# A change to a kernel

A Trainium2 kernel in raw Bass. Each change is traced through the code before it is run; then its result is given, and at the end why.

## The inputs

From the reference program:

~~~python
D_MODEL = 1024
BATCH = 1
SEQ = 256
DEPTH = 1
SSD_INNER = D_MODEL
SSD_HEAD_DIM = 64
SSD_HEADS = SSD_INNER // SSD_HEAD_DIM
SSD_GROUPS = 4
SSD_STATE = 128
SSD_CHUNK = 128
SSD_CONV = 4
SSD_BC = SSD_GROUPS * SSD_STATE
SSD_CONV_CH = SSD_INNER + 2 * SSD_BC
DT_MIN = 0.001
DT_MAX = 0.1
ATT_HEAD_DIM = 64
ATT_HEADS = D_MODEL // 128
ATT_INNER = ATT_HEADS * ATT_HEAD_DIM
Q_BLOCK = 128
N_GROUPS = 4
EXPERTS_PER_GROUP = 4
N_EXPERTS = N_GROUPS * EXPERTS_PER_GROUP
TOP_K = 2
EXPERT_FF = D_MODEL // 2
IN_SIZES = (SSD_INNER, SSD_CONV_CH, SSD_HEADS, ATT_INNER, ATT_INNER, ATT_INNER, ATT_HEADS, D_MODEL, D_MODEL)
N_IN = sum(IN_SIZES)
N_MOD = 6
DEEPNORM_ALPHA = (2 * DEPTH) ** 0.25
DEEPNORM_BETA = (8 * DEPTH) ** -0.25
LN_EPS = 1e-5
DEPTH_2 = 2
HEAD_DIM = 64
ROPE_THETA = 10000.0
NORM_EPS = 1e-6
QUERY_BLOCK = 128
N_MEM = 256
SWA_HEADS = 8
SWA_KV_HEADS = 2
SWA_WINDOW = 128
NSA_HEADS = 8
NSA_KV_GROUPS = 2
NSA_CMP_BLOCK = 32
NSA_CMP_STRIDE = 16
NSA_SEL_BLOCK = 64
def setup_inputs(seed=0):
    out = dict(first_inputs(seed))
    for name, value in second_inputs(seed + 1).items():
        if name != "x":
            out[name + "_2"] = value
    return out
def setup_inputs(seed=0):
    import zlib
    import numpy as np
    out = dict(_drawn_inputs(seed))
    spreads = {}
    factors = {'b_mod': 3.553,
     'conv_b': 5.441,
     'd_skip': 3.688,
     'ssd_norm_w': 4.55,
     'b_router_group': 6.046,
     'b_router_expert': 8.0,
     'swa_sinks_2': 3.651,
     'nsa_pe_k_2': 8.0,
     'mla_q_norm_2': 3.851,
     'norm_xattn_2': 3.464}
    for name, (base, spread) in spreads.items():
        noise = np.random.default_rng([zlib.crc32(name.encode()), seed]).standard_normal(out[name].shape)
        drawn = base * np.exp(spread * noise) if base else spread * noise
        out[name] = jnp.asarray(drawn.astype(out[name].dtype))
    for name, factor in factors.items():
        out[name] = (out[name] * factor).astype(out[name].dtype)
    return out
~~~

## The kernel

This version passes the check below. Parts that the changes do not touch are left out, as marked.

~~~python
from contextlib import ExitStack
import numpy as np
import concourse.bass as bass
from concourse import mybir
F32 = mybir.dt.float32
I32 = mybir.dt.int32
ALU = mybir.AluOpType
ACT = mybir.ActivationFunctionType
AX_X = mybir.AxisListType.X
P = 128
SEQ = 256
TB = SEQ // P
D = 1024
KD = D // P
HALF = 512
# ... lines 16 to 23 left out
OFF_Z, OFF_XBC, OFF_DT, OFF_Q, OFF_K, OFF_V, OFF_F, OFF_GS, OFF_GA = (
    int(v) for v in np.cumsum([0, D, CONV_TILES * P, SSD_HEADS, 512, 512, 512, FOX_HEADS, D]))
N_GROUPS, PER_GROUP = 4, 4
# ... lines 27 to 32 stand in the diff
CMP_BLOCK, CMP_STRIDE = 32, 16
N_CMP = (SEQ - CMP_BLOCK) // CMP_STRIDE + 1
CMP = N_CMP + 1
MLA_Q, MLA_KV, MLA_QK, MLA_ROPE = 384, 256, 96, 32
XH, XD = 4, 128
D_FF = 2816
KFF = D_FF // P
# ... lines 40 to 42 left out
IN_AT = [C_AQ, C_AK, C_BQ, C_KC, C_KW, (C_KW + C_G) // 2, C_G]
SLOTS = 3
SLOT = KD * HALF
# ... lines 46 to 54 stand in the diff
        uses = self.uses[self.part]
        assert name not in uses, name
        uses.append(name)
        return self.start[self.part] + rnd * self.per[self.part] + len(uses) - 1
    def end(self, rounds):
        n = len(self.uses[self.part])
        assert rounds == 1 or n == self.per[self.part], (self.part, n, self.per[self.part])
        self.total += rounds * n
    def nth(self, part, name, rnd=0):
        return self.start[part] + rnd * self.per[part] + self.uses[part].index(name) + 1
class Steps:
    def __init__(self, eng, sem):
        self.eng, self.sem, self.base, self.n, self.rnd, self.per = eng, sem, 0, 0, 0, 0
    def begin(self, rnd, per):
        self.n, self.rnd, self.per = 0, rnd, per
    def done(self, ins):
        ins.then_inc(self.sem, 1)
        self.n += 1
    def settle(self):
        self.eng.wait_ge(self.sem, self.base + self.rnd * self.per + self.n)
    def end(self, rounds=1):
        assert rounds == 1 or self.n == self.per, (self.n, self.per)
        self.base += rounds * self.n
        self.n, self.rnd, self.per = 0, 0, 0
class Named:
    def __init__(self, sem, **parts):
        self.sem, self.parts, self.start, total = sem, {}, {}, 0
        for part, (rounds, names) in parts.items():
            self.parts[part], self.start[part] = names, total
            total += rounds * len(names)
        self.total = total
    def at(self, part, name, rnd=0):
        names = self.parts[part]
        return self.start[part] + rnd * len(names) + names.index(name) + 1
# ... lines 89 to 95 stand in the diff
                + [f"gu{i}" for i in range(KFF // 2)] + [f"fd{i}" for i in range(6)])
FOX_STEPS = [("fox", pp, qb) for pp in range(2) for qb in range(TB)]
# ... lines 98 to 109 left out
ROUND = float(1.5 * 2 ** 23)
TURN = (6.28125, float(np.float32(2 * np.pi - 6.28125) // 2 ** -21 * 2 ** -21))
TURN = (*TURN, float(np.float32(2 * np.pi - TURN[0] - TURN[1])))
# ... lines 113 to 120 stand in the diff
        per = [0] * SLOTS
        for j, name in enumerate(names):
            per[(at + j) % SLOTS] += 16 * PIECES.get(name, 1) * (name != "unused")
        seen = [0] * SLOTS
        for j, name in enumerate(names):
            s = (at + j) % SLOTS
            seen[s] += 16 * PIECES.get(name, 1) * (name != "unused")
            place[part, name] = (s, landed[s] + seen[s], per[s])
        landed = [a + rounds * b for a, b in zip(landed, per)]
# ... lines 130 to 136 stand in the diff
    with ExitStack() as ctx, nc.allow_non_contiguous_dma(reason="small vectors turned onto partitions"):
        def sb(name, shape, dt=F32):
            return ctx.enter_context(nc.sbuf_tensor(name, shape, dt))
        def sem(name):
            return ctx.enter_context(nc.semaphore(name))
        ring = sb("ring", [P, SLOTS, SLOT])
        x_rows = sb("x_rows", [P, TB, D])
        h_rows = sb("h_rows", [P, TB, D])
        h_t = sb("h_t", [P, KD, SEQ])
        ident = sb("ident", [P, P])
        tri = sb("tri", [P, SEQ])
# ... lines 148 to 168 left out
        route_b = sb("route_b", [P, N_GROUPS + N_EXPERTS])
        rt = sb("rt", [P, TB, N_GROUPS + N_EXPERTS])
        rt_s = sb("rt_s", [P, 24, TB, PER_GROUP])
# ... lines 172 to 177 stand in the diff
        var_in = sb("var_in", [P, TB])
        rstd = sb("rstd", [P, TB])
# ... lines 180 to 193 left out
        def view(at, *shape):
            n = int(np.prod(shape))
            assert at + n <= ARENA, (at, shape)
            v = arena[:, at:at + n]
            if len(shape) == 2:
                v = v.rearrange("p (a b) -> p a b", b=shape[1])
            elif len(shape) == 3:
                v = v.rearrange("p (a b c) -> p a b c", b=shape[1], c=shape[2])
            return v
        at = 0
        mod = view(at, 6, D)
        xs = view(at, TB, SSD_HEADS, SSD_P)
        at += 6 * D
# ... lines 207 to 215 stand in the diff
        conv_tanh = view(at, CONV_TILES, SEQ)
        decay = view(at, TB * SSD_GROUPS, SSD_R, P)
# ... lines 218 to 221 left out
        resid = view(at, TB, D)
# ... lines 223 to 239 left out
        at = 0
# ... lines 241 to 278 left out
        at = S_AT + 3072
# ... lines 280 to 283 left out
        def bank(name, first, n):
            ap = ctx.enter_context(nc.psum_tensor(f"ps_{name}", [P, n * HALF], F32))
            return Bank(ap, sem(f"{name}_full"), sem(f"{name}_free"))
        G0, G1 = bank("g0", 0, 1), bank("g1", 1, 1)
# ... lines 288 to 293 stand in the diff
        consts = sem("consts")
        stored = sem("stored")
# ... lines 296 to 299 left out
        sums_exp, forget_ready = sem("sums_exp"), sem("forget_ready")
        seg_exp, seg_cut, decay_ready = sem("seg_exp"), sem("seg_cut"), sem("decay_ready")
# ... lines 302 to 307 stand in the diff
        squares = Named(sem("squares"), first=(1, ["gy"]), layer=(LAYERS, norms), last=(1, ["out"]))
        var_ready = Named(sem("var_ready"), first=(1, ["h", "gy", "ln1", "h2"]), mid=(1, ["ln2"]), layer=(LAYERS, norms), last=(1, ["out"]))
        rstd_ready = Named(sem("rstd_ready"), first=(1, ["h", "gy", "ln1", "h2"]), mid=(1, ["ln2"]), layer=(LAYERS, norms), last=(1, ["out"]))
# ... lines 311 to 313 left out
        masked = Named(sem("scores_masked"), first=(1, [step_tag(s) for s in FOX_STEPS]), layer=(LAYERS, [step_tag(s) for s in LAYER_STEPS]))
        probs = Named(sem("probs_ready"), first=(1, [step_tag(s) for s in FOX_STEPS]), layer=(LAYERS, [step_tag(s) for s in LAYER_STEPS]))
# ... lines 316 to 320 left out
        used = {}
        def chunk(eng, part, name, rnd=0):
            slot, count, per = PLACE[part, name]
            eng.wait_ge(landed[slot], count + rnd * per)
            return ring[:, slot, :]
        def keys(w, k, n):
            return w[:, 0:k * n].rearrange("p (k n) -> p k n", n=n)
        block = ctx.enter_context(nc.Block())
        @block.tensor
        def _(pe):
            def claim(b, name, rnd=0):
                v = b.turn(name, rnd)
# ... lines 333 to 339 stand in the diff
                for n, b in BANKS.items():
                    b.end(rounds)
            def turned(part, tag, n, rnd=0):
# ... lines 343 to 377 left out
            def score_step(part, step, q, kk, rnd=0):
                kind, pp, qb = step
# ... lines 380 to 382 left out
                for i in range(4):
                    half, pr = divmod(i, 2)
# ... lines 385 to 440 left out
            pe.wait_ge(rows.sem, rows.at("first", "h"))
# ... lines 442 to 467 left out
            for r in range(4):
                tb, half = divmod(r, 2)
# ... lines 470 to 496 left out
            for c in range(TB):
# ... lines 498 to 504 left out
                ins.then_inc(PT.full, 1)
# ... lines 506 to 510 left out
            pe.wait_ge(rows.sem, rows.at("first", "gy"))
# ... lines 512 to 515 left out
            pe.wait_ge(rows.sem, rows.at("first", "mg"))
            turn_rows("mg", [lambda tb, k=k: gate_att[:, tb, k * P:(k + 1) * P] for k in range(KD)])
            turned("first", "mg", 4)
            for name in ["o0", "o1"]:
                product_rows("first", name, name, h_t, keys(chunk(pe, "first", name), KD, HALF), KD, 0, HALF)
            pe.wait_ge(rows.sem, rows.at("first", "h2"))
            turn_rows("h2", [lambda tb, k=k: h_rows[:, tb, k * P:(k + 1) * P] for k in range(KD)])
# ... lines 523 to 559 stand in the diff
                pe.wait_ge(in_layer, 16 * 11 + l * (16 * 11))
                pe.transpose(X.ap[:, 0:G_END], stage[0:G_END, :], ident[0:G_END, 0:G_END]).then_inc(X.full, 1)
                pe.wait_ge(rows.sem, rows.at("layer", "mix", l))
# ... lines 563 to 570 left out
                pe.wait_ge(rows.sem, rows.at("layer", "lat", l))
# ... lines 572 to 582 left out
                pe.wait_ge(rows.sem, rows.at("layer", "twice", l))
                turn_rows("nsc", [pair(kc_twice, 0, i) for i in range(4)], l)
                pe.wait_ge(rows.sem, rows.at("layer", "swa", l))
# ... lines 586 to 589 left out
                pe.wait_ge(rows.sem, rows.at("layer", "nsa", l))
# ... lines 591 to 595 left out
                pe.wait_ge(rows.sem, rows.at("layer", "blk", l))
# ... lines 597 to 602 left out
                pe.wait_ge(rows.sem, rows.at("layer", "hcv", l))
# ... lines 604 to 621 left out
                    pe.wait_ge(probs.sem, probs.at("layer", tag, l))
# ... lines 623 to 633 left out
                pe.wait_ge(rows.sem, rows.at("layer", "mk", l))
# ... lines 635 to 640 left out
                        pe.wait_ge(rows.sem, rows.at("layer", "ob", l))
# ... lines 642 to 646 left out
                pe.wait_ge(rows.sem, rows.at("layer", "merged", l))
# ... lines 648 to 651 left out
                pe.wait_ge(rows.sem, rows.at("layer", "mem", l))
# ... lines 653 to 656 left out
                pe.wait_ge(rows.sem, rows.at("layer", "xattn", l))
# ... lines 658 to 667 left out
                pe.wait_ge(rows.sem, rows.at("layer", "ffn", l))
# ... lines 669 to 674 left out
                for c in range(6):
                    w = keys(chunk(pe, "layer", f"fd{c}", l), KF, D)
                    for k in range(4 * c, min(4 * c + 4, KFF)):
                        if k % 2 == 0:
                            pe.wait_ge(G1.free, G1.nth("layer", f"gu{k // 2}", l))
# ... lines 680 to 691 left out
        def _(sync):
            last = [None] * SLOTS
# ... lines 694 to 702 stand in the diff
                    if name == "dtf":
                        return [cols(t["w_in"][0], OFF_DT, SSD_HEADS), cols(t["w_in"][0], OFF_F, FOX_HEADS)]
# ... lines 705 to 728 left out
            def load(part, name, rnd=0):
                slot, before = PLACE[part, name][0], last[PLACE[part, name][0]]
                if before:
                    where, use = used[before[0], before[1]]
                    if isinstance(where, Bank):
                        sync.wait_ge(where.full, where.nth(before[0], use, before[2]))
                    else:
                        sync.wait_ge(where, use(before[2]))
                pieces = sources(part, name, rnd)
                if name == "cmp":
                    dst = ring[:, slot, 0:2 * 16 * HD].rearrange("p (v j n) -> p v j n", v=2, j=16)
                    dsts = [dst[:, 0], dst[:, 1]]
                elif part == "layer" and name in PAIRED:
                    dst = ring[:, slot, :].rearrange("p (k r f d) -> p k f r d", k=KD, f=2, d=HD)
                    src = pieces[0].rearrange("p k (f r d) -> p k f r d", f=2, d=HD)
                    dsts, pieces = ([v[:, k, f] for k in range(KD) for f in range(2)] for v in (dst, src))
                else:
                    n = sum(s.shape[2] for s in pieces)
                    dst = ring[:, slot, 0:pieces[0].shape[1] * n].rearrange("p (k n) -> p k n", n=n)
                    at_n = np.cumsum([0] + [s.shape[2] for s in pieces])
                    dsts = [dst[:, :, int(at_n[j]):int(at_n[j + 1])] for j in range(len(pieces))]
                for d, s in zip(dsts, pieces):
                    sync.dma_start(d, s).then_inc(landed[slot], 16)
# ... lines 752 to 765 stand in the diff
            sync.wait_ge(out_ready, 1)
            sync.dma_start(out[0].rearrange("(b p) n -> p b n", p=P), h_rows[:, :, :]).then_inc(stored, 16)
            sync.wait_ge(stored, 16)
        @block.gpsimd
        def _(pool):
# ... lines 771 to 799 left out
            pool.sem_inc(consts, 1)
# ... lines 801 to 817 left out
        def _(act):
# ... lines 819 to 872 left out
            for i in range(4):
                take("first", f"xbc{i}", lambda j, i=i: xbc_pad[:, 4 * i + 2 * j:4 * i + 2 * j + 2, CONV_K - 1:])
                if i == 0:
                    act.wait_ge(sp_abs, 1)
                    act.activation(a_log_b[:, :], a_log_b[:, :], ACT.Exp)
                    act.activation(sp[:, 1], sp[:, 1], ACT.Exp, scale=-1.0).then_inc(sp_exp, 1)
# ... lines 879 to 886 left out
            for i in range(2):
                for tb, b in enumerate(G):
                    act.wait_ge(b.full, b.nth("first", f"z{i}"))
                    act.activation(z_silu[:, tb, i * HALF:(i + 1) * HALF], b.ap[:, :], ACT.Tanh, scale=0.5).then_inc(z_tanhed, 1)
# ... lines 891 to 896 left out
            act.wait_ge(X.free, X.nth("first", "sums"))
# ... lines 898 to 900 left out
            act.activation(b_rows[:, :, :], O.ap[:, :].rearrange("p (g n) -> p g n", n=SSD_N), ACT.Copy).then_inc(O.free, 1)
# ... lines 902 to 905 left out
            act.activation(states[:, :, :], S.ap[:, :].rearrange("p (g n) -> p g n", n=SSD_R * SSD_P), ACT.Copy).then_inc(S.free, 1)
# ... lines 907 to 911 left out
            copy_turned("first", "h2", 4, lambda r: h_t[:, 2 * r:2 * r + 2, :])
            act.wait_ge(route_in, 1)
# ... lines 914 to 923 stand in the diff
                    act.dma_start(stage[lo:lo + n, :], t[name][l].rearrange("(t p) -> t p", p=P)).then_inc(in_layer, 16)
                for lo, name in ((G_PEK, "nsa_pe_k_2"), (G_PEV, "nsa_pe_v_2")):
# ... lines 926 to 929 left out
                act.wait_ge(x_ready.sem, x_ready.start["layer"] + l)
# ... lines 931 to 936 left out
                act.wait_ge(var_ready.sem, var_ready.at("layer", "qn", l))
                square_rows("layer", "kvn", lambda tb: proj[:, tb, C_KV:C_KR], lambda tb: lat[:, tb, MLA_Q:], l)
                act.activation(branch_g[:, :, :], proj[:, :, C_BG:C_QA], ACT.Tanh, scale=0.5).then_inc(bg_tanhed, 1)
# ... lines 940 to 956 left out
                act.wait_ge(X.full, X.nth("layer", "cmph", l))
                act.activation(cmp_h[:, 0:2].rearrange("p v g n -> p (v g n)"), X.ap[0:HD, 0:4 * CMP], ACT.Tanh, scale=0.5).then_inc(cmp_tanhed, 1)
                for qb in range(TB):
                    tag = f"cmp0{qb}"
                    n = masked.parts["layer"].index(tag)
                    act.wait_ge(masked.sem, masked.at("layer", tag, l))
                    act.activation(scores[:, n % 2, 0, 0:P], scores[:, n % 2, 0, 0:P], ACT.Exp, scale=-1.0).then_inc(cmp_exp, 1)
# ... lines 964 to 995 left out
        def _(dve):
            st = Steps(dve, dve_steps)
            def over(v, n):
                return v.unsqueeze(2).broadcast_to([v.shape[0], v.shape[1], n])
            def across(v, n):
                return v.unsqueeze(1).broadcast_to([v.shape[0], n, v.shape[1]])
# ... lines 1002 to 1032 left out
            def mask_step(part, step, rnd=0):
                kind, pp, qb = step
                tag, nk = step_tag(step), keys_of(step)
                n = masked.parts[part].index(tag)
                scale = {"mla": MLA_QK, "x": XD}.get(kind, HD) ** -0.5
                s4 = S.ap[:, :].rearrange("p (i n) -> p i n", n=SEQ)[:, :, 0:nk]
                dst = scores[:, n % 2, :, 0:nk]
# ... lines 1040 to 1058 left out
            def finish_step(part, step, dst, rnd=0, gate=None, width=HD):
                tag = step_tag(step)
                n = masked.parts[part].index(tag)
                total, inv = den[:, n % 2, 0:4], rden[:, n % 2, 0:4]
# ... lines 1063 to 1222 left out
            for r in range(4):
                tb, half = divmod(r, 2)
# ... lines 1225 to 1259 left out
            rms_rows("first", "gy", D, LN_EPS, lambda tb: ssd_y[:, tb, :], lambda tb: ssd_y[:, tb, :]).then_inc(rows.sem, 1)
            gain_turned("first", "gy", KD, y_turned, conv_col[:, nc_:])
            for i in range(2):
                for tb, b in enumerate(G):
                    cols = slice(i * HALF, (i + 1) * HALF)
# ... lines 1265 to 1275 left out
            for i in range(2):
                for tb, b in enumerate(G):
                    cols = slice(i * HALF, (i + 1) * HALF)
                    dve.wait_ge(b.full, b.nth("first", f"o{i}"))
                    dve.scalar_tensor_tensor(resid[:, tb, cols], b.ap[:, :], 0.5, mod[:, 2, cols], ALU.mult, ALU.mult).then_inc(b.free, 1)
# ... lines 1281 to 1287 left out
            scale_shift(h_rows[:, :, :], mod[:, 4, :], mod[:, 3, :]).then_inc(rows.sem, 1)
            for tb, b in enumerate(G):
                dve.wait_ge(b.full, b.nth("first", "route"))
                dve.tensor_tensor(rt[:, tb, :], b.ap[:, 0:N_GROUPS + N_EXPERTS], route_b[:, :], ALU.add).then_inc(b.free, 1)
            for b in G:
                dve.wait_ge(b.free, b.nth("first", "route"))
            def small(i):
                return rt_s[:, i]
            def one(i):
                return rt_s[:, i, :, 0]
            def do(ins):
                st.done(ins)
                st.settle()
# ... lines 1301 to 1307 left out
            dve.tensor_tensor(small(0), rt[:, :, 0:N_GROUPS], over(one(2), N_GROUPS), ALU.subtract).then_inc(route_in, 1)
# ... lines 1309 to 1312 left out
            for tb in range(TB):
                st.done(dve.tensor_reduce(rt_s[:, 9, tb, :], rt_m[:, tb, :].rearrange("p (g e) -> p e g", g=N_GROUPS), AX_X, ALU.add))
            st.settle()
            first_best(small(9), 10, 13)
# ... lines 1317 to 1322 stand in the diff
            do(dve.tensor_tensor(one(16), one(16), one(3), ALU.mult))
            do(dve.reciprocal(one(16), one(16)))
            do(dve.tensor_scalar(one(16), one(16), 0.5, None, ALU.mult))
            do(dve.tensor_tensor(one(17), one(16), rt_s[:, 12, :, 1], ALU.mult))
            do(dve.tensor_tensor(small(18), small(13), over(one(16), PER_GROUP), ALU.mult))
            do(dve.tensor_tensor(small(19), small(15), over(one(17), PER_GROUP), ALU.mult))
            do(dve.tensor_tensor(small(18), small(18), small(19), ALU.add))
# ... lines 1330 to 1353 stand in the diff
            with dve.Fori(0, LAYERS) as l:
                st.begin(l, LAYER_DVE_STEPS)
# ... lines 1356 to 1362 left out
                dve.wait_ge(X.full, X.nth("layer", "g_col", l))
                dve.tensor_copy(g_col[:, :], X.ap[:, 0:G_END]).then_inc(X.free, 1)
                rms_rows("layer", "mix", D, RMS_EPS, lambda tb: x_rows[:, tb, :], lambda tb: h_rows[:, tb, :], l).then_inc(rows.sem, 1)
                dve.wait_ge(X.free, X.nth("layer", "g_col", l))
# ... lines 1367 to 1392 left out
                dve.wait_ge(rows.sem, rows.at("layer", "swa", l))
# ... lines 1394 to 1401 left out
                rms_rows("layer", "kvn", MLA_KV, RMS_EPS, lambda tb: proj[:, tb, C_KV:C_KR], lambda tb: lat[:, tb, MLA_Q:], l).then_inc(rows.sem, 1)
# ... lines 1403 to 1407 left out
                dve.wait_ge(rows.sem, rows.at("layer", "nsa", l))
# ... lines 1409 to 1426 left out
                for v in range(2):
                    for half in range(2):
                        lanes = slice(HD * half, HD * half + HD)
# ... lines 1430 to 1474 left out
                for qb in range(TB):
                    dve.wait_ge(O.full, O.nth("layer", f"cmp0{qb}", l))
                    g0 = branch_g[:, qb, :].rearrange("p (h b) -> p h b", b=3)[:, :, 0]
                    dve.tensor_tensor(o_b[:, qb, :].rearrange("p (h d) -> p h d", d=HD), O.ap[:, :].rearrange("p (h d) -> p h d", d=HD),
                                      over(g0, HD), ALU.mult).then_inc(O.free, 1)
# ... lines 1480 to 1483 left out
                attention("layer", WIN_STEPS, crossed(o_b), l, branch(2), end=rows.sem)
                attention("layer", MLA_STEPS, lambda s: o_c[:, s[2], s[1] * SEQ:(s[1] + 1) * SEQ].rearrange("p (i d) -> p i d", d=HD), l)
                for j, name in enumerate("abc"):
                    for half in range(2):
                        for tb, b in enumerate(G):
                            m = merged[:, tb, half * HALF:(half + 1) * HALF]
                            g = gate_t[:, tb, j * D + half * HALF:j * D + (half + 1) * HALF]
                            dve.wait_ge(b.full, b.nth("layer", f"br{name}{half}", l))
                            dve.scalar_tensor_tensor(m if j == 0 else g, g, 1.0, b.ap[:, :], ALU.add, ALU.mult).then_inc(b.free, 1)
                            if j:
                                dve.wait_ge(b.free, b.nth("layer", f"br{name}{half}", l))
# ... lines 1495 to 1500 left out
                rms_rows("layer", "mem", D, RMS_EPS, lambda tb: mem_rows[:, tb, :], lambda tb: mem_rows[:, tb, :], l).then_inc(rows.sem, 1)
# ... lines 1502 to 1507 left out
                rms_rows("layer", "xattn", D, RMS_EPS, lambda tb: x_rows[:, tb, :], lambda tb: h_rows[:, tb, :], l).then_inc(rows.sem, 1)
                gain_turned("layer", "hx", KD, h_t, g_col[:, G_XATTN:], l)
                attention("layer", X_STEPS, lambda s: o_a[:, s[2], :].rearrange("p (i d) -> p i d", d=XD), l, None, XD)
                for half in range(2):
                    for tb, b in enumerate(G):
                        x = x_rows[:, tb, half * HALF:(half + 1) * HALF]
                        dve.wait_ge(b.full, b.nth("layer", f"xo{half}", l))
                        dve.tensor_tensor(x, b.ap[:, :], x, ALU.add).then_inc(b.free, 1)
# ... lines 1516 to 1522 stand in the diff
                    dve.tensor_tensor(ff_t[:, 2 * c:2 * c + 2, :].rearrange("p k n -> p (k n)"), ff_tmp[:, 2 + c % 2, :], G1.ap[:, :], ALU.mult)\
                        .then_inc(G1.free, 1)
# ... lines 1525 to 1530 left out
                dve.sem_inc(x_ready.sem, 1)
                st.settle()
            st.end(LAYERS)
            rms_rows("last", "out", D, RMS_EPS, lambda tb: x_rows[:, tb, :], lambda tb: h_rows[:, tb, :]).then_inc(last_rows, 1)
            dve.wait_ge(last_rows, 1)
            dve.wait_ge(in_ln, 16 * 5)
            dve.tensor_tensor(h_rows[:, :, :], h_rows[:, :, :], across(x_gain, TB), ALU.mult).then_inc(out_ready, 1)
# ... lines 1538 to 1561 left out
~~~

## The check

Each version is built for the chip and then run in the instruction-level simulator with its race detector on. The run must end, and the outputs must be finite and agree with the reference within bounds. A version can fail by a data race, a semaphore race, a deadlock, NaN or inf, wrong values, a read of memory that it has not written, or a refusal by the build. The simulator fills memory that was never written with NaN and refuses most reads of bytes that still belong to an earlier tile.

## Change 1, to the kernel above

~~~diff
--- before.py
+++ after.py
@@ -27,6 +27,10 @@
 N_EXPERTS = N_GROUPS * PER_GROUP
 FF = D // 2
 KF = FF // P
+SLOT_TOKENS = P // 2
+PAIRS = N_EXPERTS // 2
+ROUNDS = SEQ // SLOT_TOKENS
+PICKS = ROUNDS * N_EXPERTS + 2
 ALPHA = float(2.0 ** 0.25)
 LAYERS = 2
 HEADS, HD = 8, 64
@@ -46,9 +50,9 @@
 G_MIX, G_XATTN, G_MEM, G_FFN, G_QN, G_KVN, G_PEK, G_PEV, G_END = (
     int(v) for v in np.cumsum([0, KD, KD, KD, KD, MLA_Q // P, MLA_KV // P, 16, 16]))
 class Bank:
-    def __init__(self, ap, full, free):
+    def __init__(self, ap, full, free, given=0):
         self.ap, self.full, self.free = ap, full, free
-        self.start, self.per, self.uses, self.total = {}, {}, {}, 0
+        self.start, self.per, self.uses, self.total = {}, {}, {}, given
     def begin(self, part, per_round):
         self.part, self.start[part], self.per[part], self.uses[part] = part, self.total, per_round, []
     def turn(self, name, rnd=0):
@@ -89,7 +93,7 @@
 MOD_CHUNKS = [f"mod{i}" for i in range(6 * D // HALF)]
 FIRST_CHUNKS = (MOD_CHUNKS + ["dtf"] + [f"xbc{i}" for i in range(4)] + ["q", "k", "v", "z0", "z1", "ga0", "ga1",
                 "gs0", "gs1", "att", "so0", "so1", "o0", "o1"])
-EXPERT_CHUNKS = ["gate", "up", "down"]
+PAIR_CHUNKS = ["gate0", "up0", "gate1", "up1", "down0", "down1"]
 GATE_CHUNKS = [f"g{i}" for i in range(6)]
 LAYER_CHUNKS = ([f"in{i}" for i in range(6)] + ["g0", "qb", "kvb", "g1", "g2", "g3", "g4", "cmp", "g5"]
                 + ["bra", "brb", "brc", "out0", "out1", "memk", "memv", "xq", "xo"]
@@ -113,8 +117,8 @@
 PI_IN = 3.1415925
 ARENA = 31100
 PIECES = {"in0": 2 * KD, "in2": 2 * KD, "dtf": 2, "cmp": 2, **{f"gu{i}": 2 for i in range(KFF // 2)}}
-PARTS = {"first": (1, FIRST_CHUNKS), "moe": (N_EXPERTS, EXPERT_CHUNKS), "layer": (LAYERS, LAYER_CHUNKS + ["unused"])}
-assert len(PARTS["layer"][1]) % SLOTS == 0 and len(EXPERT_CHUNKS) % SLOTS == 0
+PARTS = {"first": (1, FIRST_CHUNKS), "layer": (LAYERS, LAYER_CHUNKS + ["unused"])}
+assert len(PARTS["layer"][1]) % SLOTS == 0 and len(PAIR_CHUNKS) == 2 * SLOTS
 def place_chunks():
     place, at, landed = {}, 0, [0] * SLOTS
     for part, (rounds, names) in PARTS.items():
@@ -130,7 +134,6 @@
         at += rounds * len(names)
     return place
 PLACE = place_chunks()
-MOE_USES = {"G0": 2, "G1": 2, "S": 1, "P": 1, "O": 0, "X": 0}
 LAYER_USES = {"G0": 40, "G1": 40, "S": 21, "P": 21, "O": 44, "X": 28}
 LAYER_DVE_STEPS = 132
 def two_blocks(nc, t, out):
@@ -172,6 +175,8 @@
         rt_m = sb("rt_m", [P, TB, N_EXPERTS])
         back = sb("back", [P, PER_GROUP])
         gates = sb("gates", [P, TB, N_EXPERTS])
+        rounds_f = sb("rounds_f", [P, 4])
+        rounds_i = sb("rounds_i", [1, 2], I32)
         bn = sb("bn", [P, TB, 2, 6])
         mean_var = sb("mean_var", [P, TB, 2])
         square_sum = sb("square_sum", [P, TB])
@@ -207,9 +212,18 @@
         b_mod = view(at, 1, 6 * D)
         conv = view(at, CONV_TILES, SEQ)
         ssd_y = view(at + CONV_TILES * SEQ, TB, D)
-        moe_acc = view(at, TB, D)
-        expert_t = view(at + 2 * D, 4, HALF)
-        hid_t = view(at + 4 * D, KF, SEQ)
+        pick = view(at, TB, P)
+        pick_g = view(at + SEQ, TB, P)
+        pick_t = view(at + 2 * SEQ, 1, SEQ)
+        taken_t = view(at + D, KD, P)
+        pair_y = view(at + 2 * D, 1, D)
+        expert_t = view(at + 3 * D, 4, KF * SLOT_TOKENS)
+        hid_t = view(at + 4 * D, 2, KF, SLOT_TOKENS)
+        place = view(at + 4 * D + 512, TB, PICKS)
+        gate_of = view(at + 4 * D + 768, TB, PICKS)
+        slot_row = view(at + 5 * D, 1, SLOT_TOKENS)
+        picked = view(at + 5 * D + 64, TB, N_EXPERTS)
+        load_of = view(at + 5 * D + 128, 1, N_EXPERTS)
         at += 6 * D
         PAD = SEQ + CONV_K - 1
         xbc_pad = view(at, CONV_TILES, PAD)
@@ -288,6 +302,9 @@
         S, PT = bank("s", 2, 2), bank("p", 4, 2)
         O, X = bank("o", 6, 1), bank("x", 7, 1)
         G, BANKS = (G0, G1), {"G0": G0, "G1": G1, "S": S, "P": PT, "O": O, "X": X}
+        M0, M1, MO, MX = (Bank(b.ap, sem(f"expert_{n}_full"), sem(f"expert_{n}_free"), given=1)
+                          for n, b in (("g0", G0), ("g1", G1), ("o", O), ("x", X)))
+        EXPERT_BANKS = (M0, M1, MO, MX)
         landed = [sem(f"landed{s}") for s in range(SLOTS)]
         in_x, in_small, in_ln, in_stage, in_route = (sem(n) for n in ("in_x", "in_small", "in_ln", "in_stage", "in_route"))
         in_c, in_vec = sem("in_c"), sem("in_vec")
@@ -302,6 +319,11 @@
         conv_ready, xdt_ready = sem("conv_ready"), sem("xdt_ready")
         route_in, route_out = sem("route_in"), sem("route_out")
         gate_tanhed, ff_used = sem("gate_tanhed"), sem("ff_used")
+        picked_ready, rounds_ready, sums_cleared = sem("picked_ready"), sem("rounds_ready"), sem("sums_cleared")
+        expert_landed = [sem(f"expert_landed{s}") for s in range(SLOTS)]
+        expert_used = sem("expert_used")
+        pick_ready, pick_g_ready = sem("pick_ready"), sem("pick_g_ready")
+        expert_tanhed, expert_steps = sem("expert_tanhed"), sem("expert_steps")
         z_tanhed = sem("z_tanhed")
         norms = ["mix", "qn", "kvn", "mem", "xattn", "ffn"]
         x_ready = Named(sem("x_ready"), mid=(1, ["x"]), layer=(LAYERS, ["ffn"]))
@@ -333,7 +355,7 @@
                 if not (isinstance(v, int) and v == 0):
                     pe.wait_ge(b.free, v)
             def begin(part):
-                per = MOE_USES if part == "moe" else LAYER_USES if part == "layer" else {}
+                per = LAYER_USES if part == "layer" else {}
                 for n, b in BANKS.items():
                     b.begin(part, per.get(n, 0))
             def end(rounds=1):
@@ -523,37 +545,95 @@
             turned("first", "h2", 4)
             pe.wait_ge(in_route, 32)
             product_rows("first", "route", "route", h_t, route_w, KD, 0, N_GROUPS + N_EXPERTS)
+            pe.wait_ge(picked_ready, 1)
+            claim(X, "places")
+            upto, ones = tri[:, 0:P], tri[:, P:SEQ]
+            pe.matmul(X.ap[:, 0:16], upto, picked[:, 0, :], start=True, stop=True)
+            pe.matmul(X.ap[:, 16:32], ones, picked[:, 0, :], start=True, stop=False)
+            pe.matmul(X.ap[:, 16:32], upto, picked[:, 1, :], start=False, stop=True)
+            pe.matmul(X.ap[:, 32:48], ones, picked[:, 0, :], start=True, stop=False)
+            pe.matmul(X.ap[:, 32:48], ones, picked[:, 1, :], start=False, stop=True)
+            pe.matmul(X.ap[:, 48:48 + SLOT_TOKENS], ones, tri[:, 0:SLOT_TOKENS], start=True, stop=True).then_inc(X.full, 1)
             end()
-            begin("moe")
-            with pe.Fori(0, N_EXPERTS) as e:
-                wg = keys(chunk(pe, "moe", "gate", e), KD, HALF)
-                wu = None
-                for f in range(2):
-                    for b, kind in ((G0, "gate"), (G1, "up")):
-                        claim(b, f"{kind}{f}", e)
-                        if kind == "up" and wu is None:
-                            wu = keys(chunk(pe, "moe", "up", e), KD, HALF)
-                        w = wg if kind == "gate" else wu
-                        for i in range(2):
+            def gather(q, name="taken"):
+                pe.wait_ge(pick_ready, q + 1)
+                for j, b in enumerate((MO, MX)):
+                    claim(b, name, q - 1)
+                    for i in range(4):
+                        k = 4 * j + i
+                        for tb in range(TB):
+                            ins = pe.matmul(b.ap[:, i * P:(i + 1) * P], h_rows[:, tb, k * P:(k + 1) * P], pick[:, tb, :],
+                                            start=tb == 0, stop=tb == TB - 1)
+                    ins.then_inc(b.full, 1)
+            def scatter(start=False, stop=False):
+                for tb, b in enumerate((S, PT)):
+                    for half in range(2):
+                        ins = pe.matmul(b.ap[:, half * HALF:(half + 1) * HALF], pick_t[:, 0, tb * P:(tb + 1) * P],
+                                        pair_y[:, 0, half * HALF:(half + 1) * HALF], start=start, stop=stop)
+                    if stop:
+                        ins.then_inc(b.full, 1)
+            begin("mid")
+            pe.wait_ge(sums_cleared, 1)
+            claim(S, "sums")
+            claim(PT, "sums")
+            scatter(start=True)
+            for b in EXPERT_BANKS:
+                b.begin("start", 0)
+            pe.wait_ge(rounds_ready, 1)
+            n_pairs = pe.value_load(rounds_i[0:1, 1:2], min_val=PAIRS, max_val=PAIRS * ROUNDS)
+            gather(0, "taken")
+            for b in EXPERT_BANKS:
+                b.end(1)
+            for b, n in ((M0, 2), (M1, 1), (MO, 2), (MX, 2)):
+                b.begin("moe", n)
+            for b in (MO, MX):
+                pe.wait_ge(b.free, b.nth("start", "taken"))
+            with pe.Fori(0, n_pairs) as q:
+                def weights(j):
+                    pe.wait_ge(expert_landed[j % SLOTS], q * 32 + 16 * (j // SLOTS + 1))
+                    return ring[:, j % SLOTS, :]
+                for b in (MO, MX):
+                    pe.wait_ge(b.free, q * 2 + 1)
+                for e, b in enumerate((M0, M1)):
+                    claim(b, f"hidden{e}", q)
+                    for kind in range(2):
+                        w = keys(weights(2 * e + kind), KD, HALF)
+                        for f in range(KF):
+                            at_f = (kind * KF + f) * SLOT_TOKENS
                             for k in range(KD):
-                                ins = pe.matmul(b.ap[:, i * SEQ:(i + 1) * SEQ], w[:, k, (2 * f + i) * P:(2 * f + i + 1) * P], h_t[:, k, :],
-                                                start=k == 0, stop=k == KD - 1)
-                        ins.then_inc(b.full, 1)
-                used["moe", "gate"], used["moe", "up"] = (G0, "gate1"), (G1, "up1")
-                wd = keys(chunk(pe, "moe", "down", e), KF, D)
-                claim(S, "down", e)
-                claim(PT, "down", e)
-                for k in range(KF):
-                    if k % 2 == 0:
-                        pe.wait_ge(G1.free, G1.nth("moe", f"up{k // 2}", e))
-                    for tb, b in enumerate((S, PT)):
-                        for half in range(2):
-                            ins = pe.matmul(b.ap[:, half * HALF:(half + 1) * HALF], hid_t[:, k, tb * P:(tb + 1) * P],
-                                            wd[:, k, half * HALF:(half + 1) * HALF], start=k == 0, stop=k == KF - 1)
-                        if k == KF - 1:
-                            ins.then_inc(b.full, 1)
-                used["moe", "down"] = (PT, "down")
-            end(N_EXPERTS)
+                                ins = pe.matmul(b.ap[:, at_f:at_f + SLOT_TOKENS], w[:, k, f * P:(f + 1) * P],
+                                                taken_t[:, k, e * SLOT_TOKENS:(e + 1) * SLOT_TOKENS], start=k == 0, stop=k == KD - 1)
+                        ins.then_inc(expert_used if kind == 0 else b.full, 1)
+                    if e == 0:
+                        for y in (MO, MX):
+                            pe.wait_ge(y.free, q * 2 + 2)
+                        pe.wait_ge(M0.free, q * 2 + 1)
+                        scatter()
+                claim(M0, "turned", q)
+                pe.wait_ge(pick_g_ready, q + 1)
+                for tb in range(TB):
+                    ins = pe.transpose(M0.ap[:, tb * P:(tb + 1) * P], pick_g[:, tb, :], ident[:, :])
+                ins.then_inc(M0.full, 1)
+                gather(q + 1)
+                for e, b in enumerate((M0, M1)):
+                    wd = keys(weights(4 + e), KF, D)
+                    pe.wait_ge(b.free, b.nth("moe", f"hidden{e}", q))
+                    lanes = slice(e * SLOT_TOKENS, (e + 1) * SLOT_TOKENS)
+                    for half, y in enumerate((MO, MX)):
+                        if e == 0:
+                            claim(y, "out", q)
+                        for k in range(KF):
+                            ins = pe.matmul(y.ap[lanes, :], hid_t[:, e, k, :], wd[:, k, half * HALF:(half + 1) * HALF],
+                                            start=k == 0, stop=k == KF - 1)
+                        if e == 1:
+                            ins.then_inc(y.full, 1)
+                    if e == 0:
+                        ins.then_inc(expert_used, 1)
+            for y in (MO, MX):
+                pe.wait_ge(y.free, n_pairs * 2 + 2)
+            pe.wait_ge(M0.free, n_pairs * 2 + 1)
+            scatter(stop=True)
+            end()
             begin("layer")
             with pe.Fori(0, LAYERS) as l:
                 claim(X, "g_col", l)
@@ -694,9 +774,6 @@
             def sources(part, name, rnd):
                 def cols(w, lo, n):
                     return w.rearrange("(k p) n -> p k n", p=P)[:, :, lo:lo + n]
-                if part == "moe":
-                    return [{"gate": lambda: cols(t["w_gate"][0, rnd], 0, FF), "up": lambda: cols(t["w_up"][0, rnd], 0, FF),
-                             "down": lambda: cols(t["w_down"][0, rnd], 0, D)}[name]()]
                 if part == "first":
                     if name.startswith("mod"):
                         return [t["w_mod"][0].rearrange("(p k) n -> p k n", p=P)[:, :, int(name[3:]) * HALF:(int(name[3:]) + 1) * HALF]]
@@ -752,14 +829,30 @@
                 last[slot] = (part, name, rnd)
             for name in FIRST_CHUNKS:
                 load("first", name)
-            for name in EXPERT_CHUNKS:
-                load("moe", name, 0)
-            with sync.Fori(1, N_EXPERTS) as e:
-                for name in EXPERT_CHUNKS:
-                    last[PLACE["moe", name][0]] = ("moe", name, e - 1)
-                    load("moe", name, e)
-            for name in EXPERT_CHUNKS:
-                last[PLACE["moe", name][0]] = ("moe", name, N_EXPERTS - 1)
+            for name, use, rnd in last:
+                where, what = used[name, use]
+                sync.wait_ge(where.full, where.nth(name, what, rnd))
+            done_with = {"gate0": (expert_used, lambda q: q * 3 + 2), "up0": (M0.full, lambda q: M0.nth("moe", "hidden0", q)),
+                         "gate1": (expert_used, lambda q: q * 3 + 3), "up1": (M1.full, lambda q: M1.nth("moe", "hidden1", q)),
+                         "down0": (expert_used, lambda q: q * 3 + 4), "down1": (MX.full, lambda q: MX.nth("moe", "out", q))}
+            def load_pair(p, q):
+                for j, name in enumerate(PAIR_CHUNKS):
+                    where, count = done_with[PAIR_CHUNKS[(j + SLOTS) % (2 * SLOTS)]]
+                    sync.wait_ge(where, count(q if j >= SLOTS else q - 1))
+                    w = t[f"w_{name[:-1]}"][0, p * 2 + int(name[-1])].rearrange("(k p) n -> p k n", p=P)
+                    dst = ring[:, j % SLOTS, :].rearrange("p (k n) -> p k n", n=w.shape[2])
+                    sync.dma_start(dst, w).then_inc(expert_landed[j % SLOTS], 16)
+            with sync.Fori(0, PAIRS) as p:
+                load_pair(p, p)
+            sync.wait_ge(rounds_ready, 1)
+            n_rounds = sync.value_load(rounds_i[0:1, 0:1], min_val=1, max_val=ROUNDS)
+            with sync.Fori(1, n_rounds) as again:
+                with sync.Fori(0, PAIRS) as p:
+                    load_pair(p, again * PAIRS + p)
+            for s in range(SLOTS):
+                where, count = done_with[PAIR_CHUNKS[SLOTS + s]]
+                used["moe", f"slot{s}"] = (where, lambda rnd, count=count: count(n_rounds * PAIRS - 1))
+                last[s] = ("moe", f"slot{s}", 0)
             for rnd in range(LAYERS):
                 for name in LAYER_CHUNKS:
                     load("layer", name, rnd)
@@ -914,10 +1007,23 @@
             act.activation(rt_s[:, 1], rt_s[:, 0], ACT.Exp).then_inc(route_out, 1)
             act.wait_ge(route_in, 2)
             act.activation(rt_s[:, 12, :, 1:2], rt_s[:, 12, :, 0:1], ACT.Exp).then_inc(route_out, 1)
-            with act.Fori(0, N_EXPERTS) as e:
-                for f in range(2):
-                    act.wait_ge(G0.full, G0.nth("moe", f"gate{f}", e))
-                    act.activation(expert_t[:, f, :], G0.ap[:, :], ACT.Tanh, scale=0.5).then_inc(gate_tanhed, 1)
+            def take_tokens(at_q):
+                for j, b in enumerate((MO, MX)):
+                    act.wait_ge(b.full, at_q)
+                    act.activation(taken_t[:, 4 * j:4 * j + 4, :], b.ap[:, :].rearrange("p (k n) -> p k n", n=P), ACT.Copy).then_inc(b.free, 1)
+            act.wait_ge(rounds_ready, 1)
+            n_pairs = act.value_load(rounds_i[0:1, 1:2], min_val=PAIRS, max_val=PAIRS * ROUNDS)
+            take_tokens(MO.nth("start", "taken"))
+            with act.Fori(0, n_pairs) as q:
+                for e, b in enumerate((M0, M1)):
+                    act.wait_ge(b.full, b.nth("moe", f"hidden{e}", q))
+                    act.activation(expert_t[:, e, :], b.ap[:, 0:KF * SLOT_TOKENS], ACT.Tanh, scale=0.5).then_inc(expert_tanhed, 1)
+                act.wait_ge(M0.full, M0.nth("moe", "turned", q))
+                act.activation(pick_t[:, 0, :], M0.ap[:, 0:SEQ], ACT.Copy).then_inc(M0.free, 1)
+                take_tokens(MO.nth("moe", "taken", q))
+                for half, b in enumerate((MO, MX)):
+                    act.wait_ge(b.full, b.nth("moe", "out", q))
+                    act.activation(pair_y[:, 0, half * HALF:(half + 1) * HALF], b.ap[:, :], ACT.Copy).then_inc(b.free, 1)
             with act.Fori(0, LAYERS) as l:
                 for lo, name, n in ((G_MIX, "norm_mix_2", KD), (G_XATTN, "norm_xattn_2", KD), (G_MEM, "norm_mem_2", KD), (G_FFN, "norm_ffn_2", KD),
                                     (G_QN, "mla_q_norm_2", 3), (G_KVN, "mla_kv_norm_2", 2)):
@@ -1317,6 +1423,12 @@
             do(dve.scalar_tensor_tensor(small(14), small(13), -MASKED, small(9), ALU.mult, ALU.add))
             first_best(small(14), 11, 15)
             dve.tensor_tensor(one(12), one(11), one(10), ALU.subtract).then_inc(route_in, 1)
+            do(dve.tensor_tensor(small(20), small(13), small(15), ALU.add))
+            for tb in range(TB):
+                st.done(dve.tensor_tensor(picked[:, tb, :].rearrange("p (g e) -> p g e", g=N_GROUPS), over(rt_s[:, 8, tb, :], PER_GROUP),
+                                          across(rt_s[:, 20, tb, :], N_GROUPS), ALU.mult))
+            st.settle()
+            dve.sem_inc(picked_ready, 1)
             dve.wait_ge(route_out, 2)
             do(dve.tensor_reduce(one(3), small(1), AX_X, ALU.add))
             do(dve.tensor_scalar(one(16), rt_s[:, 12, :, 1], 1.0, None, ALU.add))
@@ -1330,24 +1442,67 @@
             for tb in range(TB):
                 st.done(dve.tensor_tensor(gates[:, tb, :].rearrange("p (g e) -> p g e", g=N_GROUPS), over(rt_s[:, 8, tb, :], PER_GROUP),
                                           across(rt_s[:, 18, tb, :], N_GROUPS), ALU.mult))
-            st.done(dve.memset(moe_acc[:, :, :], 0.0))
-            st.settle()
-            with dve.Fori(0, N_EXPERTS) as e:
-                for f in range(2):
-                    dve.wait_ge(gate_tanhed, 2 * e + f + 1)
-                    dve.scalar_tensor_tensor(expert_t[:, 2 + f, :], expert_t[:, f, :], 1.0, G0.ap[:, :], ALU.add, ALU.mult).then_inc(G0.free, 1)
-                    dve.wait_ge(G1.full, G1.nth("moe", f"up{f}", e))
-                    dve.wait_ge(G0.free, G0.nth("moe", f"gate{f}", e))
-                    dve.tensor_tensor(hid_t[:, 2 * f:2 * f + 2, :].rearrange("p k n -> p (k n)"), expert_t[:, 2 + f, :], G1.ap[:, :], ALU.mult)\
-                        .then_inc(G1.free, 1)
-                for tb, b in enumerate((S, PT)):
-                    dve.wait_ge(b.full, b.nth("moe", "down", e))
-                    dve.scalar_tensor_tensor(moe_acc[:, tb, :], b.ap[:, :], gates[:, tb, bass.ds(e, 1)], moe_acc[:, tb, :], ALU.mult, ALU.add)\
+            st.done(dve.memset(pick_t[:, 0, :], 0.0))
+            st.done(dve.memset(pair_y[:, 0, :], 0.0))
+            st.done(dve.memset(place[:, :, PICKS - 2:], 0.0))
+            st.done(dve.memset(gate_of[:, :, PICKS - 2:], 0.0))
+            st.settle()
+            for i in range(ROUNDS):
+                st.done(dve.tensor_copy(gate_of[:, :, i * N_EXPERTS:(i + 1) * N_EXPERTS], gates[:, :, :]))
+            st.settle()
+            dve.sem_inc(sums_cleared, 1)
+            dve.wait_ge(X.full, X.nth("first", "places"))
+            st.done(dve.tensor_copy(load_of[:, 0, :], X.ap[:, 32:48]))
+            st.done(dve.tensor_copy(slot_row[:, 0, :], X.ap[:, 48:48 + SLOT_TOKENS]))
+            do(dve.tensor_tensor(place[:, :, 0:N_EXPERTS], X.ap[:, 0:32].rearrange("p (t e) -> p t e", t=TB), picked[:, :, :], ALU.mult))
+            dve.sem_inc(X.free, 1)
+            for i in range(1, ROUNDS):
+                st.done(dve.tensor_scalar(place[:, :, i * N_EXPERTS:(i + 1) * N_EXPERTS], place[:, :, 0:N_EXPERTS],
+                                          -float(i * SLOT_TOKENS), None, ALU.add))
+            do(dve.tensor_reduce(rounds_f[:, 0:1], load_of[:, 0, :], AX_X, ALU.max))
+            do(dve.tensor_scalar(rounds_f[:, 1:2], rounds_f[:, 0:1], float(SLOT_TOKENS) + 0.5, 1.0, ALU.is_ge, ALU.add))
+            for i in range(2, ROUNDS):
+                do(dve.scalar_tensor_tensor(rounds_f[:, 1:2], rounds_f[:, 0:1], float(i * SLOT_TOKENS) + 0.5, rounds_f[:, 1:2], ALU.is_ge, ALU.add))
+            do(dve.tensor_scalar(rounds_f[:, 2:3], rounds_f[:, 1:2], float(PAIRS), None, ALU.mult))
+            do(dve.tensor_copy(rounds_i[:, :], rounds_f[0:1, 1:3]))
+            for b in EXPERT_BANKS:
+                dve.sem_inc(b.full, 1)
+                dve.sem_inc(b.free, 1)
+            dve.sem_inc(expert_used, 1)
+            dve.sem_inc(rounds_ready, 1)
+            def pick_slots(q, dst, gate):
+                for j in range(2):
+                    for tb in range(TB):
+                        c = bass.ds(q * 2 + j, 1)
+                        d = dst[:, tb, j * SLOT_TOKENS:(j + 1) * SLOT_TOKENS]
+                        if gate:
+                            ins = dve.tensor_scalar(d, slot_row[:, 0, :], place[:, tb, c], gate_of[:, tb, c], ALU.is_equal, ALU.mult)
+                        else:
+                            ins = dve.tensor_scalar(d, slot_row[:, 0, :], place[:, tb, c], None, ALU.is_equal)
+                return ins
+            n_pairs = dve.value_load(rounds_i[0:1, 1:2], min_val=PAIRS, max_val=PAIRS * ROUNDS)
+            pick_slots(0, pick, False).then_inc(pick_ready, 1)
+            pick_slots(0, pick_g, True).then_inc(pick_g_ready, 1)
+            dve.wait_ge(MX.full, MX.nth("start", "taken"))
+            es = Steps(dve, expert_steps)
+            with dve.Fori(0, n_pairs) as q:
+                es.begin(q, 2)
+                dve.wait_ge(MX.full, q * 2 + 1)
+                pick_slots(q + 1, pick, False).then_inc(pick_ready, 1)
+                for e, b in enumerate((M0, M1)):
+                    n = KF * SLOT_TOKENS
+                    dve.wait_ge(expert_tanhed, q * 2 + e + 1)
+                    es.done(dve.scalar_tensor_tensor(expert_t[:, 2 + e, :], expert_t[:, e, :], 1.0, b.ap[:, 0:n], ALU.add, ALU.mult))
+                    es.settle()
+                    dve.tensor_tensor(hid_t[:, e, :, :].rearrange("p k n -> p (k n)"), expert_t[:, 2 + e, :], b.ap[:, n:2 * n], ALU.mult)\
                         .then_inc(b.free, 1)
+                dve.wait_ge(M0.full, M0.nth("moe", "turned", q))
+                pick_slots(q + 1, pick_g, True).then_inc(pick_g_ready, 1)
+            for tb, b in enumerate((S, PT)):
+                dve.wait_ge(b.full, b.nth("mid", "sums"))
+                dve.tensor_tensor(resid[:, tb, :], b.ap[:, :], mod[:, 5, :], ALU.mult).then_inc(b.free, 1)
             for b in (S, PT):
-                dve.wait_ge(b.free, b.nth("moe", "down", N_EXPERTS - 1))
-            st.done(dve.tensor_tensor(resid[:, :, :], moe_acc[:, :, :], across(mod[:, 5, :], TB), ALU.mult))
-            st.settle()
+                dve.wait_ge(b.free, b.nth("mid", "sums"))
             residual_norm("mid", "ln2", ln_rows[:, 2, :], ln_rows[:, 3, :]).then_inc(x_ready.sem, 1)
             dve.wait_ge(x_ready.sem, 1)
             st.end()
@@ -1516,7 +1671,7 @@
                 rms_rows("layer", "ffn", D, RMS_EPS, lambda tb: x_rows[:, tb, :], lambda tb: h_rows[:, tb, :], l).then_inc(rows.sem, 1)
                 gain_turned("layer", "hf", KD, h_t, g_col[:, G_FFN:], l)
                 for c in range(KFF // 2):
-                    dve.wait_ge(gate_tanhed, 2 * N_EXPERTS + (KFF // 2) * l + c + 1)
+                    dve.wait_ge(gate_tanhed, l * (KFF // 2) + c + 1)
                     dve.scalar_tensor_tensor(ff_tmp[:, 2 + c % 2, :], ff_tmp[:, c % 2, :], 1.0, G0.ap[:, :], ALU.add, ALU.mult).then_inc(G0.free, 1)
                     dve.wait_ge(G1.full, G1.nth("layer", f"gu{c}", l))
                     dve.wait_ge(G0.free, G0.nth("layer", f"gu{c}", l))
~~~

### Trace

1. Hunks in order.
 - Constants: SLOT_TOKENS=64, PAIRS=8, ROUNDS=4, PICKS=66.
 - `Bank` gains `given`. The "moe" part leaves `PARTS`; MOE_USES goes.
 - SBUF: `rounds_f`, `rounds_i`; arena views from `at`=6D (pick, pick_g, pick_t, taken_t, pair_y, expert_t, hid_t, place, gate_of, slot_row, picked, load_of).
 - PSUM aliases M0/M1/MO/MX on g0/g1/o/x; new semaphores.
 - PE: places matmuls, gather, scatter, dynamic pair loop.
 - sync: `load_pair`. ACT: take_tokens, tanh, copies. DVE: picks, rounds, loop. The layer's `gate_tanhed` count is rebased.

2. Arena extents, relative to 6D. pick 0..256, pick_g ..512, pick_t ..768, taken_t 1024..2048, pair_y 2048..3072, expert_t 4·256 at 3072..4096, hid_t 2·4·64=512 at 4096..4608, place 132 words at 4608..4740, gate_of at 4864..4996, slot_row 5120..5184, picked 32 words at 5184..5216, load_of at 5248..5264. Nothing overlaps and all stay under 6144. The underlying conv and ssd_y are dead by h2 on the printed lines: "gy" is transposed by PE long before the "route" product that DVE waits on. Whether a left-out early DMA fills this range cannot be seen.

3. Meaning of the places. `upto` as lhsT gives sum over s of tri[s,t]·picked[s,e], a 1-based rank if tri is upper triangular with ones in its second half. Its fill is left out. slot_row is the column sum, 1..64. Block 1 adds `ones`·picked0. Unpicked rows become 0, which never equals 1..64; round i subtracts 64i. Does X survive five start=True groups in one bank? Each group finishes before the next starts, and the PSUM page of the Trainium skill says `first_mm` clears bits, not data. The values stay.

4. Rounds. load 60: 1; 65: (65≥64.5)+1=2; 200: 1+1+1+1=4. rounds_i = [rounds, 8·rounds], both steps settled by `do`. The last trip looks ahead to q+1: q=31 reads columns 64, 65, zeroed by the memset; for one round, q=7 reads columns 16, 17, which are written. In bounds.

5. Initial counts. DVE gives full=free=1 to four banks and 1 to expert_used, then rounds_ready. "start": MO/MX claim with rnd −1 and per 0 gives 1; full becomes 2, and ACT brings free to 2. "moe" starts: M0 1, M1 1, MO 2, MX 2. Uses per trip: M0 hidden0, turned; M1 hidden1; MO/MX taken, out. These match 2,1,2,2, in the order the code claims them.

6. PE trip q=0. The top wait y.free≥1 is weak, but the wait for "start" (2) precedes the loop. hidden0 claims M0.free≥1. Scatter waits for y.free≥2 and M0.free≥1 and multiplies zeros: pick_t and pair_y are cleared before `sums_cleared`. turned claims 2, gather(1) claims MO.free≥2, out claims ≥3. At q=3 the top needs 7, which is taken of trip 2 (2+2·2+1=7); scatter needs 8, out of trip 2, and M0.free 7, turned of trip 2. After the loop 2n+2 and 2n+1 name the last out and turned. All agree.

7. Accumulation in S and PT across the loop: `scatter(start=True)` once, each half a whole bank, then start=False, and nothing else writes those four banks until stop=True. Bits stay set, so every later scatter adds. DVE reads only after mid "sums".

8. down output: lhsT hid_t[:, e, k, :] is [128,64], output partitions 0..63 then 64..127. The e=1 start clears only the upper two quadrants, so the e=0 result remains. MO and MX get their increment at e=1. Legal and complete.

9. Cross-engine reuse. taken_t: ACT rewrites it after gather(q+1), which follows every hidden matmul of q on PE. pick: DVE waits MX.full≥2q+1, the end of gather(q); for q=0 the explicit "start" wait gives 2. pick_g: DVE waits for turned. hid_t at q+1 needs tanh of q+1, which follows PE's down of q. expert_t[2+e]: the read of q increments M.free, which PE claims before filling again. pair_y: ACT writes after out, later than scatter in PE order, and MATMULs complete in program order by the skill. Same-engine read-after-write on DVE is held by `es.settle()` at 2q+1, 2q+2.

10. Weights. Slot 0 carries gate0 and up1, slot 1 up0 and down0, slot 2 gate1 and down1. PE waits 32q+16, then 32q+32. sync q=0: j=0 needs M1.full≥1, j=1 expert_used≥1, j=2 MX.full≥2 (start gather, which needs no weights); j=3 expert_used≥2, j=4 M0.full≥2, j=5 expert_used≥3. At q=1: M1.full≥2 (hidden1 of 0), expert_used≥4, MX.full≥4. Each names the slot's previous reader. Can two DMAs share one count in flight? No: the second load waits for PE's use of the first.

11. Could expert_used≥1 be met by PE first? PE starts only after rounds_ready, which DVE issues after its own increment. M0.free has DVE and ACT incrementers, but turned is issued only after hidden0's free, so they are ordered.

12. Cycle search. DVE publishes pick q+1 before needing tanh; ACT publishes out q−1 before hidden q; PE's turned needs DVE's hidden0 and the previous pick_g. Each wait names an earlier event. An inner sync loop with n_rounds=1 makes zero trips; nothing printed shows that as illegal.

13. Bank aliases at entry: X is freed by `dve.sem_inc(X.free, 1)` before rounds_ready, G0/G1 by the route reads. O's last first-part evacuation is h2's, by ACT's `copy_turned`, whose body lies in left-out lines; PE waits for it in `turned("first", "h2", 4)`. At exit M1 is waited before its down, the others in step 6, so layer claims are covered. h_rows is read by the last gather before stop=True, ahead of `residual_norm("mid")`.

14. Ring handover: first-part users are waited before the experts; afterwards `used["moe", slot]` gives counts at n_rounds·8−1 for up1, down0, down1. first has 31 chunks, so layer starts in slot 1; landed totals no longer include experts, whose loads use expert_landed. `gate_tanhed` now counts only the layer: 11l+c+1.

15. Operands: two [P,1] fp32 pointer scalars share a dtype; the PSUM inputs come one per DVE instruction; GpSimd gains none. The tanh form yields 2·silu, balanced by the existing 0.5 in one(16). Gates enter once, through pick_g.

16. Weighing: no fault is found. The riskiest new access is the overwriting of `pick` under gather, closed by `dve.wait_ge(MX.full, q * 2 + 1)` together with the "start" wait. Remaining doubt lies in tri's unseen fill, O's unseen evacuation and the build's handling of dynamic loops. The forecast is a pass.

Verdict before the run: it passes the check (chance of passing: 80 in 100).

### Result

The version deadlocked.

~~~text
DeadlockException: Deadlock detected!
simulate(): machine quiescent with 8 timeline(s) still parked — deadlock:
  The program has branches, so an instruction said to be still to come may never run.
  Core 0: SP is stuck at I-3614 (DMACopy, kernel.py:844): expert_used (Sem159) is 25 and must be >= 26. Everything found on this core that adds to it has run; DVE I-5376 (EventSemaphore, just before kernel.py:1483) is the last in program order.
  Core 0: PE is stuck at I-6531 (FusedRegOps, just before kernel.py:380): landed1 (Sem121) is 160 and must be >= 416. SP I-3638 (DMACopy, kernel.py:828) would add 16, but comes 10 instructions after I-3614, where SP is stuck; 65 more instructions would add to it.
  Core 0: PL is stuck at I-4014 (TensorTensor, kernel.py:896): var_ready (Sem167) is 6 and must be >= 7. DVE I-5533 (TensorScalarPtr, kernel.py:1116) adds 1 on each pass of its loop, and DVE is stuck in that loop at I-5563; 6 more instructions would add to it.
  Core 0: DVE is stuck at I-5563 (EventSemaphore, just before kernel.py:1529): g0_free (Sem101) is 31 and must be >= 33. ACT I-4306 (Activation, kernel.py:938) would add 1, but ACT is stuck at it; 39 more instructions would add to it.
  Core 0: ACT is stuck at I-4306 (Activation, kernel.py:938): g0_full (Sem100) is 31 and must be >= 32. PE I-1357 (Matmult, kernel.py:380) would add 1, but comes 8 instructions after I-6531, where PE is stuck; 39 more instructions would
~~~

## Trying a fix

SP wants expert_used >= 26, but holds 25 and all adders have run. PE adds three per trip and DVE one: 1 + 3·8 = 25, so n_pairs was 8 and n_rounds 1. In `load_pair`, `up1` waits for q*3+2; q = 8 gives 26. That q arises only from `again * PAIRS + p` with again = 1. So `with sync.Fori(1, n_rounds) as again:` ran its body once though both bounds were 1, contrary to step 12. SP never reaches the layer loads, so PE waits on landed1, 160 of 416. DVE, ACT and PL wait behind it; ACT's line is cut. A repair must make every dynamic loop's first trip valid. Starting at zero after `rounds_ready` does; the separate first pass gains nothing, since its first load already awaits DVE's M1.full increment just before `rounds_ready`.

~~~diff
--- before.py
+++ after.py
@@ -843,9 +843,7 @@
                     dst = ring[:, j % SLOTS, :].rearrange("p (k n) -> p k n", n=w.shape[2])
                     sync.dma_start(dst, w).then_inc(expert_landed[j % SLOTS], 16)
-            with sync.Fori(0, PAIRS) as p:
-                load_pair(p, p)
             sync.wait_ge(rounds_ready, 1)
             n_rounds = sync.value_load(rounds_i[0:1, 0:1], min_val=1, max_val=ROUNDS)
-            with sync.Fori(1, n_rounds) as again:
+            with sync.Fori(0, n_rounds) as again:
                 with sync.Fori(0, PAIRS) as p:
                     load_pair(p, again * PAIRS + p)
~~~

With n_rounds = 1, SP now issues exactly eight pairs; q runs 0 to 7 and the last expert_used wait asks for 25. More rounds continue the same counts, and the handover still names n_rounds·8−1. No wait cycle appears, because DVE reaches `rounds_ready` without expert weights. SBUF is unchanged. The new risks are register expressions over nested loops starting at zero, and a race or wrong value that the deadlock hid in the layers. Chance of passing: 86 in 100.

The patched version passed the check.

The run confirms that starting at zero cures the deadlock. The patch drops the separate first pass in `sync` and keeps the rest of the change; it was not run on a chip. Runs with `n_rounds` above 1 remain unproven. The first two expert loads lose their freedom to go slightly before `rounds_ready`. "A repair must make every dynamic loop's first trip valid" is too strong: skipping the loop when `n_rounds` is 1 would also serve.

## Why change 1 failed

A `Fori` whose runtime upper bound equals its start still enters its body here; the rule comes from the message's counts together with the code. Before the change, `with sync.Fori(1, N_EXPERTS) as e:` had constant bounds and fifteen real trips, so it never met the case. A chip would hang too if it follows the same branches, since no remaining instruction adds to the awaited semaphore. That is not run.

The trace in hindsight. Step 12 went wrong: "An inner sync loop with n_rounds=1 makes zero trips; nothing printed shows that as illegal". It took Python's empty range for the meaning of a runtime-bounded `Fori`, and closed on the absence of a rule.

The printed code made this the case to test. `min_val=1` admits `n_rounds` = 1 against a loop that starts at 1. It is also the only new dynamic loop that can be empty, because `n_pairs` is at least 8.

Step 12's claim that "Each wait names an earlier event" is false for that trip. Step 10 recounts correctly for q = 0 and q = 1, but never set the last counts against what PE produces. Step 16 named dynamic loops as a doubt and did not follow it to a count. Step 3 speaks of five `start=True` groups in X; the code has four, which does not alter its conclusion. The patched version starts at zero, so its first trip is always wanted.

To carry over. When a change adds a `Fori` whose runtime upper bound can equal its start, do not assume zero trips. Run the body once on paper, compare its waits with the other engines' final counts, and look for a start that makes the first trip valid or a guard that skips it.
